# A change to a kernel

A Trainium2 kernel in raw Bass. Each change is traced through the code before it is run; then its result is given, and at the end why.

## The inputs

From the reference program:

~~~python
D_MODEL = 1024
BATCH = 1
SEQ = 512
DEPTH = 1
D_MIX = D_MODEL
N_MIXERS = 4
GROUP_W = D_MIX // N_MIXERS
HEAD_DIM = 64
N_HEADS_G = GROUP_W // HEAD_DIM
SSD_STATE = 128
SSD_CONV = 4
SSD_CHUNK = 128
RWKV_DECAY_LORA = 32
RWKV_A_LORA = 32
RWKV_GATE_LORA = 64
RWKV_GN_EPS = 64e-5
GLA_DK = GROUP_W // 2
GLA_HEAD_K = GLA_DK // N_HEADS_G
GLA_GATE_LORA = 16
GLA_GATE_TAU = 16.0
GLA_CHUNK = 64
MLSTM_CONV = 4
MLSTM_CHUNK = 64
N_EXPERTS = 32
TOP_K = 4
D_EXPERT = D_MODEL
SWIGLU_LIMIT = 7.0
SWIGLU_ALPHA = 1.702
EXPERT_BLOCK = 128
PLE_DIM = 256
DEEPNORM_ALPHA = (2 * DEPTH) ** 0.25
DEEPNORM_BETA = (8 * DEPTH) ** -0.25
LN_EPS = 1e-5
NORM_EPS = 1e-5
SSD_SPLITS = (GROUP_W, GROUP_W, SSD_STATE, SSD_STATE, N_HEADS_G)
RWKV_SPLITS = (GROUP_W, GROUP_W, GROUP_W, RWKV_DECAY_LORA, RWKV_A_LORA, RWKV_GATE_LORA)
GLA_SPLITS = (GLA_DK, GLA_DK, GROUP_W, GLA_GATE_LORA, GROUP_W)
MLSTM_SPLITS = (GROUP_W, GROUP_W, GROUP_W, N_HEADS_G, N_HEADS_G, GROUP_W)
DEPTH_2 = 2
def setup_inputs(seed=0):
    out = dict(first_inputs(seed))
    for name, value in second_inputs(seed + 1).items():
        if name != "x":
            out[name + "_2"] = value
    return out
def setup_inputs(seed=0):
    import zlib
    import numpy as np
    out = dict(_drawn_inputs(seed))
    spreads = {}
    factors = {'mlstm_i_b': 8.0,
     'da_lambda_2': 3.295,
     'da_norm_g_2': 21.443,
     'hg_lb_fwd_2': 8.0,
     'hg_lb_bwd_2': 8.0,
     'hg_norm_g_2': 29.585,
     'conv_b_2': 6.618,
     'mem_2': 3.163,
     'w_mem_kv_2': 3.192}
    for name, (base, spread) in spreads.items():
        noise = np.random.default_rng([zlib.crc32(name.encode()), seed]).standard_normal(out[name].shape)
        drawn = base * np.exp(spread * noise) if base else spread * noise
        out[name] = __import__('jax').numpy.asarray(drawn.astype(out[name].dtype))
    for name, factor in factors.items():
        out[name] = (out[name] * factor).astype(out[name].dtype)
    return out
~~~

## The kernel

This version passes the check below. Parts that the changes do not touch are left out, as marked.

~~~python
from contextlib import ExitStack, contextmanager
import numpy as np
import concourse.bass as bass
from concourse import mybir
F32 = mybir.dt.float32
I32 = mybir.dt.int32
F32R = mybir.dt.float32r
ALU = mybir.AluOpType
ACT = mybir.ActivationFunctionType
AX = mybir.AxisListType
P = 128
S = 512
# ... lines 13 to 16 left out
EXPERTS, TOP_K, FE = 32, 4, 1024
# ... lines 18 to 27 left out
GQ, GK, GV, GOG = 13, 14, 15, 17
# ... lines 29 to 47 left out
    shared, first = np.zeros((P, CONST_W), np.float32), np.zeros((P, FIRST_W), np.float32)
# ... lines 49 to 109 left out
def pack_columns(i):
    c = np.zeros((P, COLS_W), np.float32)
    for name, (o, n) in COLS.items():
# ... lines 113 to 118 left out
        elif name == "da_lambda_2":
# ... lines 120 to 138 left out
def stage(nc, *names):
    with ExitStack() as ctx:
        sems = [ctx.enter_context(nc.semaphore(n)) for n in names]
# ... lines 142 to 146 left out
def lasting(nc, *names):
    with ExitStack() as ctx:
        sems = [ctx.enter_context(nc.semaphore(n)) for n in names]
# ... lines 150 to 152 left out
class Own:
    def __init__(self, eng, sem):
        self.eng, self.sem, self.n = eng, sem, 0
    def __call__(self, ins):
        self.n += 1
        ins.then_inc(self.sem, 1)
        self.eng.wait_ge(self.sem, self.n)
# ... lines 160 to 162 left out
    def all(self):
        self.eng.wait_ge(self.sem, self.n)
class Kit:
    def __init__(self, nc, const, cols):
        self.nc, self.const, self.cols, self.first, self.mu, self.made = nc, const, cols, None, None, 0
# ... lines 168 to 185 left out
def load(K, pairs):
    nc = K.nc
    with stage(nc, "loaded") as (block, loaded):
        @block.sync
        def _(sp):
            for dst, src in pairs:
                sp.dma_start(dst, src).then_inc(loaded, 16)
            sp.wait_ge(loaded, 16 * len(pairs))
# ... lines 194 to 206 left out
def project(K, w, n_tiles, kt, high, low, n, out, residual=None, alpha=1.0, ring=4):
# ... lines 208 to 210 left out
    with ExitStack() as ctx:
# ... lines 212 to 215 left out
        with stage(nc, *[f"loaded{r}" for r in range(ring)], "high_ready", "low_ready", "product", "taken") as (block, *sems):
            loaded, (high_ready, low_ready, product, taken) = sems[:ring], sems[ring:]
            @block.sync
            def _(sp):
                for r in range(ring):
                    sp.dma_start(raw[:, r, :], w[r]).then_inc(loaded[r], 16)
                if rounds > 1:
                    with sp.Fori(1, rounds) as i:
# ... lines 224 to 227 left out
            def _(act):
# ... lines 229 to 235 left out
                if rounds > 1:
                    with act.Fori(1, rounds) as i:
                        round_of(i, False)
            @block.vector
            def _(dve):
# ... lines 241 to 249 left out
                def round_of(i, first):
                    for r in range(ring):
# ... lines 252 to 255 left out
                        elif not first:
                            take(i - 1, ring - 1)
                round_of(0, True)
                if rounds > 1:
                    with dve.Fori(1, rounds) as i:
# ... lines 261 to 263 left out
            def _(pe):
# ... lines 265 to 279 left out
                if rounds > 1:
                    with pe.Fori(1, rounds) as i:
# ... lines 282 to 332 left out
class Norm:
    def __init__(self, K, x, gain, bias, mu, spare, sq, root, sems, idle, high=None, low=None):
        self.idle = idle
        self.K, self.x, self.gain, self.bias, self.mu, self.spare, self.sq = K, x, gain, bias, mu, spare, sq
# ... lines 337 to 370 left out
    def pe_early(self, pe, last, offset):
        quarter_sums(self.K, self.spare, last)
# ... lines 373 to 481 left out
def transposes(K, items):
    nc = K.nc
    with ExitStack() as ctx:
        bank = K.ps(ctx, "bank", [P, 4, NT, P])
        with stage(nc, "turned", "taken_v", "taken_a") as (block, turned, taken_v, taken_a):
            @block.tensor
            def _(pe):
                for n, (src, dst) in enumerate(items):
                    rows, wide = src.shape[0], src.shape[1] // P
                    if n >= 4:
                        pe.wait_ge(taken_a if n % 2 else taken_v, (n - 4) // 2 + 1)
                    for j in range(wide):
# ... lines 494 to 497 left out
            def _(dve):
                for n, (src, dst) in enumerate(items):
# ... lines 500 to 503 left out
            def _(act):
                for n, (src, dst) in enumerate(items):
# ... lines 506 to 516 left out
        self.loaded, (self.w_high, self.w_low, self.product, self.taken), self.stored = sems[3:5], sems[5:9], sems[9:11]
# ... lines 518 to 569 left out
def recurrences(K, U, e, ends, g, bonus, y, memory):
    nc = K.nc
    L = [slice(c * P, (c + 1) * P) for c in range(NT)]
    MID = P // 2 - 1
# ... lines 574 to 578 left out
    with ExitStack() as ctx:
# ... lines 580 to 584 left out
        memory.wl.append(K.sb(ctx, "kv_low1", [P, D], F32R))
# ... lines 586 to 614 left out
        with stage(nc, *names, *MEMORY_SEMS) as (block, *sems):
# ... lines 616 to 648 left out
            def _(pe):
# ... lines 650 to 660 left out
                def turn(n):
# ... lines 662 to 763 left out
                turn(0)
                turn(1)
# ... lines 766 to 770 left out
                turn(2)
                turn(3)
# ... lines 773 to 776 left out
                turn(4)
                turn(5)
# ... lines 779 to 1151 left out
def opening(K, a, x, y, U, lora, gate_up, g, bonus, e):
    nc = K.nc
    L = [slice(c * P, (c + 1) * P) for c in range(NT)]
    MID = P // 2 - 1
# ... lines 1156 to 1161 left out
    with ExitStack() as c1:
# ... lines 1163 to 1167 left out
        at = K.sb(c1, "at", [P, 2, S])
# ... lines 1169 to 1191 left out
        py, pz, pzt = ([G[:, 2 * f + i, :].rearrange("p (g t) -> p g t", t=64) for i in range(2)] for f in range(3))
# ... lines 1193 to 1215 left out
        with stage(nc, *names) as (block, *sems):
# ... lines 1217 to 1241 left out
            def _(pe):
# ... lines 1243 to 1262 left out
                def lora_products():
                    pe.wait_ge(const_in, 64)
                    pe.wait_ge(th_ready, 3)
                    for f, rows in enumerate((slice(0, 32), slice(32, 64), slice(64, 128))):
# ... lines 1267 to 1281 left out
                def turn(n):
# ... lines 1283 to 1294 left out
                def pair(c):
                    if c == 0:
                        pe.wait_ge(bonus_ready, 1)
                    elif c == 1:
# ... lines 1299 to 1403 left out
                turn(0)
                turn(1)
# ... lines 1406 to 1412 left out
                for n in range(2, 6):
                    turn(n)
                tile(BEFORE, 0)
                for c in range(NT):
                    pair(c)
# ... lines 1418 to 1447 left out
            def _(act):
# ... lines 1449 to 1513 left out
                def gates_in():
# ... lines 1515 to 1517 left out
                    for k, (name, r) in enumerate((("ssd_dt_bias", ROW_DT), ("mlstm_i_b", ROW_I), ("mlstm_f_b", ROW_F))):
# ... lines 1519 to 1567 left out
            def _(dve):
# ... lines 1569 to 1597 left out
                def update(n):
# ... lines 1599 to 1609 left out
                    elif n < LAST:
# ... lines 1611 to 1616 left out
                def conv(i, back):
                    u, name, t = CONVS[i]
                    turn = U[:, GOG + i % 2, :]
                    if back == 0:
# ... lines 1621 to 1624 left out
                        step.go(nc.vector.tensor_scalar(turn, U[:, u, :], K.col(name + "_w", 12 + t), K.col(name + "_b", t), ALU.mult, ALU.add))
                    else:
                        step.all()
                        ins = nc.vector.scalar_tensor_tensor(turn[:, back:S], U[:, u, 0:S - back], K.col(name + "_w", 4 * (3 - back) + t),
                                                             turn[:, back:S], ALU.mult, ALU.add)
# ... lines 1630 to 1633 left out
                def mask_of(c, q):
# ... lines 1635 to 1637 left out
                    for odd in (0, 1):
                        last = nc.vector.tensor_tensor(pk[c % 2][q][:, 2 * odd:2 * odd + 2, :],
                                                       G[:, odd, 256:256 + 2 * P].rearrange("p (h t) -> p h t", h=2),
                                                       K.c("causal" if q else "strict").unsqueeze(1).to_broadcast([P, 2, P]), ALU.mult)
                    last.then_inc(pk_masked, 1)
# ... lines 1643 to 1652 left out
                def gates_cumulate():
# ... lines 1654 to 1659 left out
                    mid, last = by_chunk[:, :, MID:MID + 1], by_chunk[:, :, P - 1:P]
                    step.go(nc.vector.tensor_copy(decay_ends[:, :, 0:1], mid))
                    step.go(nc.vector.tensor_tensor(decay_ends[:, :, 1:2], last, mid, ALU.subtract))
                    step.go(nc.vector.tensor_copy(decay_ends[:, :, 2:3], last))
# ... lines 1664 to 1711 left out
                mid, last = runs(b)[:, :, MID:MID + 1], runs(b)[:, :, P - 1:P]
                e8 = ends[:, :, :, :].rearrange("p t c e -> p (t c) e")
                step.go(nc.vector.tensor_copy(e8[:, :, 0:1], mid))
                step.go(nc.vector.tensor_tensor(e8[:, :, 1:2], last, mid, ALU.subtract))
                step.go(nc.vector.tensor_copy(e8[:, :, 2:3], last))
# ... lines 1717 to 1792 left out
def arrival(K, a, x, y, gates, kept, saved, gain, bias):
    nc = K.nc
    with ExitStack() as ctx:
# ... lines 1796 to 1814 left out
        at = K.sb(ctx, "at", [P, NT, 8], mybir.dt.uint32)
# ... lines 1816 to 1818 left out
        one = K.sb(ctx, "onehot", [P, NT, TOP_K, EXPERTS])
# ... lines 1820 to 1829 left out
        with stage(nc, *names, *NORM_SEMS) as (block, *sems):
# ... lines 1831 to 1870 left out
            def _(pe):
# ... lines 1872 to 1903 left out
                def turn(k):
# ... lines 1905 to 1914 left out
                turn(0)
                turn(1)
# ... lines 1917 to 1920 left out
                for k in range(2, DT):
                    turn(k)
# ... lines 1923 to 1947 left out
            def _(dve):
# ... lines 1949 to 1985 left out
                for j in range(NT):
                    step.go(nc.vector.max_index(at[:, j, :], top[:, j, :], lg[:, j, :]))
                step.all()
                step(nc.vector.tensor_copy(atf[:, :, :], at[:, :, :]))
                for j in range(NT):
                    step.go(nc.vector.tensor_tensor(one[:, j, :, :], K.c("iota", P, 0, EXPERTS).unsqueeze(1).to_broadcast([P, TOP_K, EXPERTS]),
                                                    atf[:, j, 0:TOP_K].unsqueeze(2).to_broadcast([P, TOP_K, EXPERTS]), ALU.is_equal))
                dve.wait_ge(exps, 1)
                step(nc.vector.tensor_reduce(total[:, :, :], ex[:, :, :], AX.X, ALU.add))
                step(nc.vector.reciprocal(total[:, :, :], total[:, :, :]))
                step(nc.vector.tensor_tensor(ex[:, :, :], ex[:, :, :], total[:, :, :].to_broadcast([P, NT, TOP_K]), ALU.mult))
                step(nc.vector.tensor_tensor(one[:, :, :, :].rearrange("p j k e -> p (j k) e"), one[:, :, :, :].rearrange("p j k e -> p (j k) e"),
                                             ex[:, :, :].rearrange("p j k -> p (j k)").unsqueeze(2).to_broadcast([P, NT * TOP_K, EXPERTS]), ALU.mult))
                step(nc.vector.tensor_tensor(one[:, :, 0:2, :], one[:, :, 0:2, :], one[:, :, 2:4, :], ALU.add))
                step(nc.vector.tensor_tensor(gates[:, :, :], one[:, :, 0, :], one[:, :, 1, :], ALU.add))
CHUNKS = 12
CW = 2048
SLOTS = P
AHEAD = 2
HELD, RAW = 6, 8
PARTS = 4
TRASH = S
ROWS = S + SLOTS
PAIRS = 6
# ... lines 2010 to 2034 stand in the diff
    b_in, bias = a["exp_b_down"], a["bias_parts"]
    with ExitStack() as ctx:
        over = K.sb(ctx, "over", [1, 2], I32)
        few = K.sb(ctx, "few", [EXPERTS, 2])
        counted_e = K.sb(ctx, "counted_e", [EXPERTS, 1])
        rank_of = K.sb(ctx, "rank_of", [EXPERTS, 1])
        room_e = K.sb(ctx, "room_e", [EXPERTS, 1])
        pick = K.sb(ctx, "pick", [EXPERTS, EXPERTS])
        order = K.sb(ctx, "order", [1, EXPERTS], I32)
        gfirst = K.sb(ctx, "gfirst", [P, NT, 4], F32R)
        gpair = K.sb(ctx, "gpair", [P, NT, 2, 4])
        trash = K.sb(ctx, "trash", [P, 2])
        spare = K.sb(ctx, "spare", [P, 1])
        idx = K.sb(ctx, "idx", [P, 2], I32)
        back = K.sb(ctx, "back", [P, 2], I32)
        back_right = K.sb(ctx, "back_right", [P, 1], I32)
        gneg = K.sb(ctx, "gneg", [P, 2])
        top = K.sb(ctx, "top7", [P, 2])
        pos = K.sb(ctx, "pos", [P, NT, EXPERTS])
        gpart = K.sb(ctx, "gpart", [P, NT, EXPERTS, 4], F32R)
        routed = K.sb(ctx, "routed", [P, NT, EXPERTS])
        right_ones = K.sb(ctx, "right_ones", [P, HALF])
        b_down = K.sb(ctx, "b_down", [P, 2 * P])
        vc = K.sb(ctx, "vc", [P, 512])
        y = K.sb(ctx, "y", [P, 2, D])
        with ExitStack() as held:
# ... lines 2061 to 2075 left out
            with ExitStack() as parts:
                wh = K.sb(parts, "wh", [P, PARTS, CW], F32R)
                wl = K.sb(parts, "wl", [P, PARTS, CW], F32R)
            more_raw = K.sb(held, "more_raw", [P, 2 * PARTS, CW])
# ... lines 2080 to 2091 left out
        gate_rows, late_rows, spill_rows = vc[:, :], hb[0:EXPERTS, 0, :], hb[0:EXPERTS, 1, :]
        spare_raw = place_y[:, :, :].rearrange("p (a b) n -> p a (b n)", a=2)
        sel32, brow32, left_ones, right_ones = sel.bitcast(F32), brow.bitcast(F32), ones.bitcast(F32)[:, 0:HALF], right_ones[:, :]
        more, back_pick, room = y[0:EXPERTS, 0, 0:EXPERTS], y[0:EXPERTS, 0, EXPERTS:2 * EXPERTS], y[:, 0, 2 * EXPERTS:3 * EXPERTS]
        before = y[:, 0, P:2 * P - EXPERTS].rearrange("p (j e) -> p j e", j=NT - 1)
        ranked = y[:, 0, 2 * P:3 * P].rearrange("p (j e) -> p j e", j=NT)
        routed0 = y[:, 1, 0:P].rearrange("p (j e) -> p j e", j=NT)
        before0, pos_first = y[:, 1, P:P + NT - 1], y[:, 1, P + NT:P + 2 * NT]
        place_first = pu[:, 0, 0:NT]
        left_rows, right_rows = y[:, 0, 3 * P:3 * P + 1], y[:, 0, 3 * P + 1:3 * P + 2]
        late = sg[:, 0:P].rearrange("p (j e) -> p j e", j=NT)
        with stage(nc, *[f"loaded{r}" for r in range(RAW)], *[f"more_loaded{r}" for r in range(2 * PARTS)], "pair_gates", "first_mask", "first_placed", "first_high", "picked", "rank_made", "ranks_ready", "order_made", "order_ready", "back_made", "back_ready", "late_mixed", "mask_ready", "placed", "few_ready", "number_ready", "g_high", "copied", "gates_turned",
                   "gates_taken", "late_ready", "late_turned", "late_taken", "spilled", "counted", "cleared", "step_done", "down_in", "over_ready", "bias_in", "w_high", "w_low", "used", "relu", "sigmoid",
                   "h_ready", "own", "turned", "t_high", "t_low", "sel_ready", "slots_ready", "idx_ready", "gathered",
                   "x_turned", "rows_high", "rows_low", "y_ready", "scattered", "trash_ready", "ones_ready", "spared", "issued", "returned", "paid",
                   "down_made", "down_added", *REST_SEMS, *EMBED_SEMS, *NORM_SEMS) as (block, *sems):
            loaded, more_loaded = sems[:RAW], sems[RAW:RAW + 2 * PARTS]
            n_own = len(sems) - len(REST_SEMS) - len(EMBED_SEMS) - len(NORM_SEMS)
            (pair_gates, first_mask, first_placed, first_high, picked, rank_made, ranks_ready, order_made, order_ready, back_made, back_ready, late_mixed, mask_ready, placed, few_ready, number_ready, g_high, copied, gates_turned, gates_taken, late_ready, late_turned, late_taken, spilled, counted,
             cleared, step_done, down_in, over_ready, bias_in, w_high, w_low, used, relu, sigmoid, h_ready, own, turned, t_high, t_low, sel_ready, slots_ready,
             idx_ready, gathered, x_turned, x_high, x_low, y_ready, scattered, trash_ready, ones_ready, spared, issued, returned, paid, down_made, down_added) = sems[RAW + 2 * PARTS:n_own]
            n_rest = n_own + len(REST_SEMS)
            rest = RestOfExperts(K, ctx, sems[n_own:n_rest], over, over_ready, a["mixture_in"], w, a["exp_b_gu"], spill, x, pu, pd)
            ple = Embedding(K, ctx, sems[n_rest:], a, x, gain, shift, [pu[:, 0, :], pu[:, 1, :]], [pu[:, 2, :], pu[:, 3, :], pt[:, :]],
                            pd[:, 0, :], pd[:, 1, :])
# ... lines 2117 to 2135 stand in the diff
            def _(sp):
                def expert_at(rank):
                    return sp.value_load(order[0:1, bass.ds(rank, 1)], min_val=0, max_val=EXPERTS - 1)
                def chunk_in(e, m, slot):
                    to, arrived, _ = slot
                    sp.dma_start(to, w[bass.ds(e, 1), m, :, :].rearrange("a p n -> (a p) n")).then_inc(arrived, 16)
                def unit(n, following):
                    if n.pair:
                        left, right = expert_at(n.rank), expert_at(n.rank + 1)
                        for c in range(2 * CHUNKS):
                            if c < RAW:
# ... lines 2147 to 2154 stand in the diff
                        return
# ... lines 2156 to 2162 stand in the diff
                    if n.first:
                        sp.wait_ge(order_ready, 1)
                sp.dma_start(b_down[:, :], b_in).then_inc(down_in, 16)
                all_units(sp, unit)
                sp.wait_ge(spilled, 16)
                sp.wait_ge(saved, 16)
                sp.wait_ge(w_low, (WIDE - 1) * CHUNKS + 7)
                ple.sync_proj(sp)
                sp.wait_ge(w_low, (WIDE - 1) * CHUNKS + 8)
                ple.sync_p(sp)
                rest.sync(sp, used)
                sp.wait_ge(used, (UNITS - 1) * CHUNKS + 8)
                for n in range(3):
                    ple.sync_gate(sp, n)
                sp.wait_ge(scattered, (UNITS + PAIRS) * 16)
                ple.sync_y(sp)
                for n in range(3, DT):
                    ple.sync_gate(sp, n)
            @block.gpsimd
            def _(pool):
                def bias_rows(rank, row, first=False):
                    e = 0 if first else pool.value_load(order[0:1, bass.ds(rank, 1)], min_val=0, max_val=EXPERTS - 1)
                    for g in range(4):
                        pool.dma_start(brow[32 * g + row:32 * g + row + 2, :].bitcast(F32),
                                       bias[bass.ds(e, 1), :, g * 512:(g + 1) * 512].rearrange("a b n -> (a b) n")).then_inc(bias_in, 16)
                def bias_of(n):
                    bias_rows(n.rank, 0, n.first)
                    if n.pair:
                        bias_rows(n.rank + 1, 2)
# ... lines 2192 to 2196 left out
                def scatter_rows(rows, odd):
                    n = rows.shape[0]
                    pool.indirect_dma_start(y_rows, bass.IndirectOffsetOnAxis(rows, 0), y[0:n, odd, :], None,
                                            bounds_check=S - 1, oob_is_err=False, compute_op=ALU.add).then_inc(scattered, 16)
                def scatter(n):
                    pool.wait_ge(y_ready, n.at * 2)
                    pool.sem_inc(issued, 1)
                    scatter_rows(back[0:HALF if n.behind else SLOTS, 1 - n.odd:2 - n.odd], 1 - n.odd)
                def scatter_right(n):
                    pool.wait_ge(scattered, (n.at + n.pairs - 1) * 16)
                    pool.sem_inc(issued, 1)
                    scatter_rows(back_right[:, :], 1 - n.odd)
                def unit(n, following):
                    if n.first:
                        gather(0, 0)
                        pool.wait_ge(ones_ready, 5)
                        bias_of(n)
                        pool.wait_ge(late_taken, 2)
                        pool.dma_start(spill, spill_rows).then_inc(spilled, 16)
                        pool.wait_ge(order_ready, 1)
                        pool.wait_ge(x_low, 2)
                    else:
                        scatter(n)
                    if not n.last:
                        if not n.first:
                            pool.wait_ge(x_low, n.at * 2 + 2)
                        gather(n.at + 1, 1 - n.odd)
                        if n.behind:
                            scatter_right(n)
                        pool.wait_ge(used, n.at * CHUNKS + 2)
                        pool.sem_inc(issued, 1)
                        bias_of(following)
                    if not n.first:
                        pool.wait_ge(scattered, (n.at + n.pairs) * 16)
                        pool.sem_inc(returned, 1)
                pool.sem_inc(returned, 2)
                nc.gpsimd.memset(back_right[0:HALF, :], TRASH).then_inc(cleared, 1)
                nc.gpsimd.memset(rows[:, :], 0.0).then_inc(cleared, 1)
                pool.wait_ge(cleared, 2)
                pool.wait_ge(kept, 16 * NT)
                all_units(pool, unit)
                scatter(Unit(UNITS, WIDE, 0, 0, 0, PAIRS, 0, 0))
                pool.wait_ge(scattered, (UNITS + PAIRS) * 16)
                pool.sem_inc(returned, 1)
            @block.tensor
            def _(pe):
                def slots(n):
                    pe.wait_ge(sel_ready, n.at + 1)
                    if n.pair:
                        pe.wait_ge(pair_gates, n.rank + 2)
                    for part in range(2 if n.pair else 1):
                        o = slice(HALF * part, HALF * part + HALF) if n.pair else slice(0, SLOTS)
                        for j in range(NT):
                            mm = nc.tensor.matmul(pslot[o, 0:4], (sel32 if n.pair else sel)[:, j, o],
                                                  gpair[:, j, part, :] if n.pair else gfirst[:, j, :] if n.first else gpart[:, j, bass.ds(n.rank, 1), :].rearrange("p a b -> p (a b)"),
                                                  start=(j == 0), stop=(j == NT - 1))
# ... lines 2253 to 2260 left out
                def turn(n, c):
# ... lines 2262 to 2269 left out
                def biases(n):
                    pe.wait_ge(bias_in, n.bias)
                    pe.wait_ge(x_low, n.at * 2 + 2)
                    for g in range(4):
                        r = slice(32 * g, 32 * g + 32)
                        if n.pair:
# ... lines 2276 to 2284 left out
                def between(n, following, m, kk):
                    if (m, kk) == ((6, 1) if n.pair else (5, 1)):
                        turn(n, 0)
                    if (m, kk) == (9, 0):
                        turn(n, 1)
                    if not n.last and kk == 3:
                        if m == 2:
                            slots(following)
                        if m in (8, 9):
                            turn_x(following, m - 8)
                def wide_chunk(n, following, m):
                    kh, g = halves(m)
                    pe.wait_ge(w_low, n.wide * CHUNKS + (m + 1))
                    ready(n, m, g, kh)
                    o, lh, ll = (pu[:, g, :], Xh, Xl) if m < 8 else (pd[:, g, :], hh, hl)
                    for kk in range(4):
                        k = 4 * kh + kk
                        c = slice(kk * 512, (kk + 1) * 512)
                        end = kh == 1 and kk == 3
                        nc.tensor.matmul(o, lh[:, k, :], wh[:, m % PARTS, c], start=(m >= 8 and kh == 0 and kk == 0), stop=False)
                        nc.tensor.matmul(o, lh[:, k, :], wl[:, m % PARTS, c], start=False, stop=False)
                        mm = nc.tensor.matmul(o, ll[:, k, :], wh[:, m % PARTS, c], start=False, stop=end)
                        if kk == 3:
                            mm.then_inc(used, 1)
                        between(n, following, m, kk)
                def pair_chunk(n, following, m):
# ... lines 2311 to 2317 left out
                    for kk in range(4):
                        k = 4 * kh + kk
                        c = slice(kk * 512, (kk + 1) * 512)
                        begin, end = m >= 8 and kh == 0 and kk == 0, kh == 1 and kk == 3
                        nc.tensor.matmul(o[0:HALF, :], lh[:, k, 0:HALF], left[:, c], start=begin, stop=end)
                        mm = nc.tensor.matmul(o[HALF:SLOTS, :], lh[:, k, HALF:SLOTS], right[:, c], start=begin, stop=end)
                        if kk == 3:
                            mm.then_inc(used, 1)
                        between(n, following, m, kk)
                def unit(n, following):
                    biases(n)
                    for m in range(CHUNKS):
                        if n.pair:
                            pair_chunk(n, following, m)
                        else:
                            wide_chunk(n, following, m)
                first = Unit(0, 0, EXPERTS - 1, 64, 0, 0, 0, 0, first=True)
# ... lines 2335 to 2372 left out
                nc.tensor.matmul(number, few[:, 0:1], K.c("ones", EXPERTS, 0, 2), start=True, stop=True).then_inc(number_ready, 1)
                pe.wait_ge(back_ready, 1)
                output_bias(3)
                pe.wait_ge(late_taken, 1)
                nc.tensor.matmul(late_back, back_pick, late_rows, start=True, stop=True).then_inc(late_mixed, 1)
                for i in range(4, DT):
                    pe.wait_ge(down_added, i - 3)
                    output_bias(i)
                K.keep_busy(pu[:, 3, :], 512)
                pe.wait_ge(over_ready, 1)
                pe.wait_ge(late_taken, 2)
                turn_x(first, 0)
                turn_x(first, 1)
                K.keep_busy(pu[:, 3, :], 512)
                pe.wait_ge(ones_ready, 5)
                pe.wait_ge(down_added, 5)
                all_units(pe, unit)
                rest.tensor(pe, y_ready)
                ple.tensor(pe)
            @block.scalar
            def _(act):
                def high_part(n, m):
                    piece, arrived, count = slot_of(n, m)
                    act.wait_ge(arrived, count)
# ... lines 2397 to 2403 stand in the diff
                def weighted(at, odd, d):
                    act.wait_ge(used, at * CHUNKS + (11 + d))
                    if d == 0:
                        act.wait_ge(returned, at + 1)
                        act.wait_ge(paid, at * 2 + 2)
                    nc.scalar.activation(y[:, odd, d * 512:(d + 1) * 512], pd[:, d, :], ACT.Copy, scale=gneg[:, odd:odd + 1]).then_inc(y_ready, 1)
                def gate(n, c):
                    act.wait_ge(used, n.at * CHUNKS + (4 * c + 2))
                    nc.scalar.activation(rl[:, :], pu[:, 2 * c, :], ACT.Relu, scale=-1.0, bias=top[:, 0:1]).then_inc(relu, 1)
                    act.wait_ge(relu, n.at * 2 + (c + 1))
                    nc.scalar.activation(sg[:, :], rl[:, :], ACT.Sigmoid, scale=-SWIGLU_ALPHA, bias=top[:, 1:2]).then_inc(sigmoid, 1)
                def turned_part(at, c, pair):
                    act.wait_ge(turned, at * 2 + (c + 1))
                    src = pt[:, :].rearrange("p (a b) -> p a b", a=4)
                    if pair:
                        nc.scalar.activation(h32[:, 4 * c:4 * c + 4, :], src, ACT.Copy).then_inc(t_low, 1)
                    else:
                        nc.scalar.activation(hh[:, 4 * c:4 * c + 4, :], src, ACT.Copy).then_inc(t_high, 1)
                def x_part(n, half):
                    act.wait_ge(x_turned, n.at * 2 + (half + 1))
                    src = px[:, half, :].rearrange("p (a b) -> p a b", a=4)
                    if n.pair:
                        nc.scalar.activation(X32[:, 4 * half:4 * half + 4, :], src, ACT.Copy).then_inc(x_low, 1)
                    else:
                        nc.scalar.activation(Xh[:, 4 * half:4 * half + 4, :], src, ACT.Copy).then_inc(x_high, 1)
                def unit(n, following):
                    for m in range(CHUNKS):
                        if not n.pair and (not n.first or m >= 2):
                            high_part(n, m)
                        if not n.first:
                            if m == 0 and not n.behind:
                                turned_part(n.at - 1, 1, False)
                                x_part(n, 0)
                                x_part(n, 1)
                            if m in (2, 3):
                                weighted(n.at - 1, 1 - n.odd, m - 2)
                        if m in (5, 9):
                            gate(n, (m - 5) // 4)
                        if m == 8:
                            turned_part(n.at, 0, n.pair)
                    if n.pair:
                        turned_part(n.at, 1, True)
                        x_part(following, 0)
                        x_part(following, 1)
# ... lines 2448 to 2454 left out
                start = Unit(0, 0, EXPERTS - 1, 64, 0, 0, 0, 0, first=True)
# ... lines 2456 to 2464 left out
                all_units(act, unit)
                turned_part(UNITS - 1, 1, False)
                ple.scalar_p(act)
                act.wait_ge(w_low, (WIDE - 1) * CHUNKS + 10)
                ple.scalar_proj(act)
                for d in (0, 1):
                    weighted(UNITS - 1, 1, d)
# ... lines 2472 to 2474 left out
            def _(dve):
# ... lines 2476 to 2479 left out
                def low_part(n, m):
                    dve.wait_ge(w_high, n.wide * CHUNKS + (m + 1))
                    nc.vector.tensor_tensor(wl[:, m % PARTS, :], slot_of(n, m)[0], wh[:, m % PARTS, :], ALU.subtract).then_inc(w_low, 1)
# ... lines 2483 to 2485 left out
                def valued(n, c):
                    dve.wait_ge(used, n.at * CHUNKS + (4 * c + 4))
# ... lines 2488 to 2490 left out
                def turned_low(wide, c):
                    dve.wait_ge(t_high, wide * 2 + (c + 1))
                    nc.vector.tensor_tensor(hl[:, 4 * c:4 * c + 4, :], pt[:, :].rearrange("p (a b) -> p a b", a=4),
                                            hh[:, 4 * c:4 * c + 4, :], ALU.subtract).then_inc(t_low, 1)
                def x_part(n, half):
                    dve.wait_ge(x_high, n.wide * 2 + (half + 1))
                    nc.vector.tensor_tensor(Xl[:, 4 * half:4 * half + 4, :], px[:, half, :].rearrange("p (a b) -> p a b", a=4),
                                            Xh[:, 4 * half:4 * half + 4, :], ALU.subtract).then_inc(x_low, 1)
                def select(n):
                    if not n.first:
                        dve.wait_ge(slots_ready, n.at)
                    if n.pair:
                        nc.vector.tensor_copy(gpair[:, :, :, :], gpart.bitcast(F32)[:, :, bass.ds(n.rank, 2), :]).then_inc(pair_gates, 2)
                        nc.vector.tensor_tensor(sel[:, :, :].rearrange("p j (a s) -> p j a s", a=2),
                                                K.c("iota", P, 0, HALF).unsqueeze(1).unsqueeze(1).to_broadcast([P, NT, 2, HALF]),
                                                pos[:, :, bass.ds(n.rank, 2)].unsqueeze(3).to_broadcast([P, NT, 2, HALF]),
                                                ALU.is_equal).then_inc(sel_ready, 1)
                    elif n.first:
                        nc.vector.tensor_tensor(sel[:, :, :], K.c("iota").unsqueeze(1).to_broadcast([P, NT, SLOTS]),
                                                pos_first.unsqueeze(2).to_broadcast([P, NT, SLOTS]), ALU.is_equal).then_inc(sel_ready, 1)
                    else:
                        nc.vector.tensor_tensor(sel[:, :, :], K.c("iota").unsqueeze(1).to_broadcast([P, NT, SLOTS]),
                                                pos[:, :, bass.ds(n.rank, 1)].to_broadcast([P, NT, SLOTS]), ALU.is_equal).then_inc(sel_ready, 1)
# ... lines 2514 to 2518 left out
                def pay(at, odd, pair=False):
# ... lines 2520 to 2522 left out
                    if pair:
                        nc.vector.tensor_copy(back_right[HALF:SLOTS, :], idx[HALF:SLOTS, odd:odd + 1])
                    nc.vector.tensor_copy(back[:, odd:odd + 1], idx[:, odd:odd + 1]).then_inc(paid, 1)
                def unit(n, following):
                    for m in range(CHUNKS):
                        if m == 0 and not n.first and not n.behind:
                            turned_low(n.wide - 1 if not n.pair else n.wide, 1)
                        if m == 0 and n.behind:
                            x_part(n, 0)
                            x_part(n, 1)
                        if not n.pair and (not n.first or m >= 2):
                            low_part(n, m)
                        if n.first and m in (2, 3, 4):
                            add_down(m + 3)
                        if n.first and m == 6:
                            dve.wait_ge(spilled, 16)
                        if m == 0 and not n.first and not n.pair and not n.behind:
                            x_part(n, 0)
                            x_part(n, 1)
                        if not n.last:
                            if m == 2:
                                select(following)
                            if m == 5:
                                index(following.at, 1 - n.odd)
                            if m == 8 and n.pair:
                                pay(following.at, 1 - n.odd, following.pair)
                        if m in (5, 9):
                            gated(n, (m - 5) // 4)
                        if m in (6, 10):
                            valued(n, (m - 6) // 4)
                        if m == 8 and not n.pair:
                            turned_low(n.wide, 0)
                    if not n.last and not n.pair:
                        pay(following.at, 1 - n.odd, following.pair)
                step = Own(dve, step_done)
                start = Unit(0, 0, EXPERTS - 1, 64, 0, 0, 0, 0, first=True)
# ... lines 2559 to 2600 left out
                nc.vector.tensor_copy(order[:, :], order_row).then_inc(order_ready, 1)
                step.go(nc.vector.memset(room[:, 0:FEW], float(HALF)))
                step.go(nc.vector.memset(room[:, FEW:EXPERTS], float(SLOTS)))
# ... lines 2604 to 2614 left out
                step(nc.vector.tensor_scalar(room_e[:, :], rank_of[:, :], float(FEW), float(-HALF), ALU.is_lt, ALU.mult))
# ... lines 2616 to 2632 left out
                all_units(dve, unit)
                turned_low(WIDE - 1, 1)
                ple.vector_p(dve)
                ple.vector_proj(dve)
                rest.vector(dve, used)
                dve.wait_ge(used, UNITS * CHUNKS)
# ... lines 2639 to 2641 left out
class RestOfExperts:
    def __init__(self, K, ctx, sems, over, over_ready, x_in, w, bias, late, out, pu, pd):
        self.nc, self.over, self.over_ready, self.x_in, self.w, self.bias, self.late, self.out, self.pd = K.nc, over, over_ready, x_in, w, bias, late, out, pd
        self.pg, self.pv = pu[:, 0:2, :], pu[:, 2:4, :]
        (self.ones_ready, self.x_loaded, self.loaded, self.up, self.clipped, self.sigmoid, self.value, self.glu, self.down, self.added) = sems
# ... lines 2647 to 2656 left out
    def some(self, eng):
        eng.wait_ge(self.over_ready, 1)
        return eng.If(eng.value_load(self.over[0:1, 0:1]) > 0)
    def done(self, eng):
        eng.wait_ge(self.added, EXPERTS * DT + 2)
    def sync(self, sp, used):
        with self.some(sp):
            sp.wait_ge(used, UNITS * CHUNKS)
            sp.dma_start(self.x[:, :, :], self.x_in).then_inc(self.x_loaded, 16)
            with sp.Fori(0, EXPERTS) as e:
# ... lines 2667 to 2675 left out
    def tensor(self, pe, y_ready):
        nc, wt = self.nc, self.wt
        with self.some(pe):
            pe.wait_ge(y_ready, UNITS * 2)
            pe.wait_ge(self.ones_ready, 1)
            pe.wait_ge(self.x_loaded, 16)
            with pe.Fori(0, EXPERTS) as e:
                for j in range(FJ):
                    if j % 4 == 0:
                        pe.wait_ge(self.loaded, e * (16 * CHUNKS + 32) + (16 * j + 96))
# ... lines 2686 to 2695 left out
                pe.wait_ge(self.loaded, e * (16 * CHUNKS + 32) + (16 * CHUNKS + 32))
# ... lines 2697 to 2705 left out
    def scalar(self, act):
        with self.some(act):
            with act.Fori(0, EXPERTS) as e:
# ... lines 2709 to 2712 left out
    def vector(self, dve, used):
        nc, gt, vl, value = self.nc, self.gt, self.vl, self.value
        with self.some(dve):
            dve.wait_ge(used, UNITS * CHUNKS)
# ... lines 2717 to 2719 left out
            with dve.Fori(0, EXPERTS) as e:
                dve.wait_ge(self.loaded, e * (16 * CHUNKS + 32) + 96)
# ... lines 2722 to 2742 left out
class Embedding:
# ... lines 2744 to 2762 left out
        self.y_in, self.loaded = sems[:NT], sems[NT:NT + 3]
# ... lines 2764 to 2778 left out
    def tensor(self, pe):
# ... lines 2780 to 2793 left out
        def turn(k):
# ... lines 2795 to 2822 left out
        for k in range(DT):
            turn(k)
# ... lines 2825 to 2898 left out
def first_block(K, a, x, outer):
    nc = K.nc
    with ExitStack() as ctx:
# ... lines 2902 to 2904 left out
        with ExitStack() as c2:
# ... lines 2906 to 2913 left out
            U = K.sb(c2, "U", [P, U_TILES, S])
            K.first = K.sb(c2, "first", [P, FIRST_W])
# ... lines 2916 to 2930 left out
FIRST_TILES = 3
# ... lines 2932 to 2939 left out
def mixers(K, a, layer, x, cs, sn, gain, bias):
# ... lines 2941 to 2943 left out
    with ExitStack() as ctx:
# ... lines 2945 to 2950 left out
        with ExitStack() as c1:
# ... lines 2952 to 3026 left out
            def order(d):
# ... lines 3028 to 3030 left out
            def query_side(ap, i, d):
                return ap.rearrange("p g (n two m) -> p g n two m", two=2, m=half_of(i))[:, :, :, 0 if d else 1, :]
            def masked(mask, i, d, wide):
                m = mask.bitcast(I32).rearrange("p (n two m) -> p n two m", two=2, m=half_of(i))[:, :, 0 if d else 1, :]
                return m.unsqueeze(1).to_broadcast([P, wide, 64 // half_of(i), half_of(i)])
# ... lines 3036 to 3046 left out
            with stage(nc, *names) as (block, *sems):
# ... lines 3048 to 3095 left out
                def _(pe):
                    def room_for(n):
                        if n >= 31:
                            pe.wait_ge(taken, n)
                        elif n >= 2:
# ... lines 3101 to 3198 left out
                    def contributions(d):
                        pe.wait_ge(k_taken, 4 * d + 4)
                        for i in range(3):
                            c = order(d)[i]
# ... lines 3203 to 3207 left out
                    def chunk(d, i):
                        c = order(d)[i]
# ... lines 3210 to 3269 left out
                    def turn(n):
# ... lines 3271 to 3297 left out
                    def d_means(heads):
# ... lines 3299 to 3305 left out
                        for i, h in enumerate(heads):
# ... lines 3307 to 3313 left out
                    def out_unit(i, between=None):
# ... lines 3315 to 3318 left out
                        if f == 0:
# ... lines 3320 to 3323 left out
                            elif t in (0, 2):
# ... lines 3325 to 3438 left out
                    for n in range(16):
                        if n + 2 < 16:
                            scores(n + 2)
                        turn(n)
# ... lines 3443 to 3721 left out
                def _(dve):
# ... lines 3723 to 3772 left out
                    def far(d, i):
# ... lines 3774 to 3776 left out
                        wide = bb[:, :, pivot:pivot + 1].to_broadcast([P, H * S // (2 * half), half])
# ... lines 3778 to 3782 left out
                        nc.vector.tensor_tensor(zz[:, :, qs], bb[:, :, qs], wide, ALU.subtract).then_inc(offset, 1)
                        nc.vector.tensor_tensor(zz[:, :, ks], wide, bb[:, :, ks], ALU.subtract).then_inc(offset, 1)
# ... lines 3785 to 3815 left out
                    def to_end(d):
                        bb = blocks(b, P)
                        end = 0 if d else P - 1
                        dve.wait_ge(matched, 14 * d + 12)
                        nc.vector.tensor_copy(ends[:, :, :].rearrange("p h n -> p (h n)").unsqueeze(2), bb[:, :, end:end + 1]).then_inc(offset, 1)
                        nc.vector.tensor_tensor(blocks(z[2], P), bb[:, :, end:end + 1].to_broadcast([P, H * NT, P]), bb, ALU.subtract).then_inc(offset, 1)
# ... lines 3822 to 3826 left out
                    def state(d, i):
                        c = order(d)[i]
# ... lines 3829 to 3839 left out
                    def put(i):
                        c = order(1)[i]
# ... lines 3842 to 3899 left out
                    for i, name in enumerate(("hg_lb_fwd_2", "hg_lb_bwd_2")):
# ... lines 3901 to 4062 left out
                    for i in range(5, len(OUT_UNITS)):
# ... lines 4064 to 4070 left out
                        elif OUT_UNITS[i - 1][1]:
# ... lines 4072 to 4079 left out
            K.ahead = list(zip(next_raw, next_high))
def feed_forward(K, a, layer, x, gain, bias):
# ... lines 4082 to 4085 left out
    UP = 2 * FT
    UNITS = UP + 2 * DT
    with ExitStack() as ctx:
# ... lines 4089 to 4104 left out
        with stage(nc, "loaded0", "loaded1", "loaded2", "high_ready", "low_ready", "product", "centre", "sides", "silu", "full", "done",
# ... lines 4106 to 4112 left out
            following = FIRST_TILES if layer == 0 else 0
            def width(u):
                return DT * P if u < UP or u >= UNITS else PART * P
# ... lines 4116 to 4123 left out
            def _(sp):
                for u in range(FIRST_TILES, UNITS + following):
                    if u >= 6:
                        sp.wait_ge(low_ready, u - 2)
                    if u >= UNITS:
                        src = a["w_in_2"][layer + 1][TILE_AT[u - UNITS]]
                    elif u < UP:
# ... lines 4131 to 4198 left out
            def _(act):
# ... lines 4200 to 4206 left out
                def next_part(i):
                    u = UNITS + i
                    act.wait_ge(loaded[u % 3], 16 * (u // 3))
                    if i == 2:
                        act.wait_ge(product, UNITS - 1)
# ... lines 4212 to 4231 left out
                for u in range(UP + 2, UNITS):
                    high_part(u)
                early.act_warm(act)
                for i in range(following - 1):
# ... lines 4236 to 4238 left out
                if following:
# ... lines 4240 to 4242 left out
            def _(dve):
# ... lines 4244 to 4289 left out
                dve.wait_ge(product, UNITS)
# ... lines 4291 to 4304 left out
def pack_experts(gu, down):
    up = gu.reshape(EXPERTS, 2, 4, P, 2, 2, 512).transpose(0, 5, 4, 1, 3, 2, 6)
    dn = down.reshape(EXPERTS, 2, 4, P, 2, 512).transpose(0, 1, 4, 3, 2, 5)
    w = np.empty((EXPERTS, CHUNKS, P, CW), gu.dtype)
# ... lines 4309 to 4361 left out
~~~

## The check

Each version is built for the chip and then run in the instruction-level simulator with its race detector on. The run must end, and the outputs must be finite and agree with the reference within bounds. A version can fail by a data race, a semaphore race, a deadlock, NaN or inf, wrong values, a read of memory that it has not written, or a refusal by the build. The simulator fills memory that was never written with NaN and refuses most reads of bytes that still belong to an earlier tile. The race detector takes semaphore waits and drains, with what follows from them, as order. Queue order serves between TensorE's matmuls and transposes, except in the row-tile case below; on another engine it does not order a compute instruction's write after an earlier compute instruction's read, whatever the distance. It also counts as data races, when nothing orders them, two engines on one PSUM bank and 32-partition quadrant, reads included; two matmuls from different row tiles of one tiling mode into one bank and quadrant; and two Pool instructions in which different Q7 cores both read or both write the same 16 partitions, the cores being counted from each operand's start partition. A wait on an engine's compute instruction covers its earlier compute instructions. Most reads of SBUF or PSUM bytes last written under another tensor's name are refused, padding included.

## Change 1, to the kernel above

~~~diff
--- before.py
+++ after.py
@@ -2010,25 +2010,35 @@
 FEW, WIDE = 2 * PAIRS, EXPERTS - 2 * PAIRS
 UNITS = WIDE + PAIRS
 HALF = SLOTS // 2
+TURNS = 2
 class Unit:
     def __init__(self, at, wide, rank, bias, odd, pairs, turn, off, pair=False, behind=False, first=False, last=False):
         self.at, self.wide, self.rank, self.bias, self.odd, self.pairs, self.turn, self.off, self.pair = at, wide, rank, bias, odd, pairs, turn, off, pair
         self.behind, self.first, self.last = behind, first, last
 def all_units(eng, unit):
     one, two = 64, 128
-    unit(Unit(0, 0, EXPERTS - 1, one, 0, 0, 0, 0, first=True), Unit(1, 1, FEW, 2 * one, 1, 0, 0, 12))
-    with eng.Fori(0, PAIRS) as i:
-        u, l, b = i * 4, i * 3, i * (3 * one + two)
-        a0 = Unit(u + 1, l + 1, l + FEW, b + 2 * one, 1, i, i, 12)
-        a1 = Unit(u + 2, l + 1, i * 2, b + (2 * one + two), 0, i, i, 24, pair=True)
-        a2 = Unit(u + 3, l + 2, l + (FEW + 1), b + (3 * one + two), 1, i + 1, i, 36, behind=True)
-        a3 = Unit(u + 4, l + 3, l + (FEW + 2), b + (4 * one + two), 0, i + 1, i, 48)
-        a4 = Unit(u + 5, l + 4, l + (FEW + 3), b + (5 * one + two), 1, i + 1, i, 60)
-        unit(a0, a1)
-        unit(a1, a2)
-        unit(a2, a3)
-        unit(a3, a4)
-    unit(Unit(UNITS - 1, WIDE - 1, EXPERTS - 2, one + (3 * one + two) * PAIRS + one, 1, PAIRS, PAIRS, 12, last=True), None)
+    def at_place(order, i, at, wide, pairs, bias, off):
+        units = []
+        for k, pair in enumerate(order):
+            bias += two if pair else one
+            wide += 0 if pair else 1
+            rank = pairs * 2 if pair else wide + (FEW - 1)
+            units.append(Unit(at + k, wide, rank, bias, (k + 1) % 2, pairs, i, off, pair=pair, behind=k > 0 and order[k - 1]))
+            pairs += 1 if pair else 0
+            off += RAW if pair else CHUNKS
+        return units
+    first = Unit(0, 0, EXPERTS - 1, one, 0, 0, 0, 0, first=True)
+    turn = ([True] + [False] * 4) * 2
+    end = [True, False, False, True, False]
+    unit(first, at_place(turn, 0, 1, 0, 0, one, CHUNKS)[0])
+    with eng.Fori(0, TURNS) as i:
+        units = at_place(turn + [True], i, i * 10 + 1, i * 8, i * 2, i * (8 * one + 2 * two) + one, CHUNKS)
+        for n, following in zip(units, units[1:]):
+            unit(n, following)
+    units = at_place(end, TURNS, TURNS * 10 + 1, TURNS * 8, TURNS * 2, TURNS * (8 * one + 2 * two) + one, CHUNKS)
+    units[-1].last = True
+    for n, following in zip(units, units[1:] + [None]):
+        unit(n, following)
 def mixture(K, a, x, place_y, gates, kept, saved, gain, shift):
     nc = K.nc
     w, spill, x_rows, y_rows = a["exp_w"], a["expert_rows"], a["x_rows"], a["y_rows"]
@@ -2117,19 +2127,12 @@
             def slot_of(n, c):
                 v = (n.off + c) % RAW
                 where = raw[:, v, :] if v < HELD else spare_raw[:, v - HELD, :]
-                return where, loaded[v], n.turn * 96 + (16 * ((n.off + c) // RAW) + 16)
+                return where, loaded[v], n.turn * 224 + (16 * ((n.off + c) // RAW) + 16)
             def pair_slot(n, c):
-                w = [0, 4, 1, 5, 2, 6, 3, 7]
                 if c < RAW:
                     return slot_of(n, c)
-                if c < RAW + 2 * PARTS:
-                    v = w[c - RAW]
-                    again = v % PARTS >= 2
-                    return more_raw[:, v, :], more_loaded[v], (n.pairs * 32 + 16) if again else (n.pairs * 16 + 16)
-                if c < RAW + 2 * PARTS + 4:
-                    return slot_of(n, c - 2 * PARTS)
-                v = w[c - RAW - 2 * PARTS]
-                return more_raw[:, v, :], more_loaded[v], n.pairs * 32 + 32
+                v = (c % 2) * PARTS + c // 2 % PARTS
+                return more_raw[:, v, :], more_loaded[v], n.pairs * 32 + (32 if c >= RAW + 2 * PARTS else 16)
             def halves(m):
                 return (m % 2, m // 2) if m < 8 else ((m - 8) // 2, m % 2)
             @block.sync
@@ -2147,8 +2150,6 @@
                                 sp.wait_ge(w_low, n.wide * CHUNKS + (c + CHUNKS - RAW + 1))
                             elif c < RAW + 2 * PARTS:
                                 sp.wait_ge(used, n.at * CHUNKS + ((c - RAW) // 2 + 1 - PARTS))
-                            elif c < RAW + 2 * PARTS + 4:
-                                sp.wait_ge(used, n.at * CHUNKS + ((c - RAW - 2 * PARTS) // 2 + 1))
                             else:
                                 sp.wait_ge(used, n.at * CHUNKS + (c // 2 - 3))
                             chunk_in(right if c % 2 else left, c // 2, pair_slot(n, c))
@@ -2156,7 +2157,7 @@
                     e = 0 if n.first else expert_at(n.rank)
                     for m in range(CHUNKS):
                         if m < RAW and n.behind:
-                            sp.wait_ge(used, n.at * CHUNKS + ((m // 2 + 3 if m < 4 else m // 2 + 7) - CHUNKS))
+                            sp.wait_ge(used, n.at * CHUNKS + (m // 2 + 1 - CHUNKS))
                         elif m >= RAW or not n.first:
                             sp.wait_ge(w_low, n.wide * CHUNKS + (m - RAW + 1))
                         chunk_in(e, m, slot_of(n, m))
@@ -2397,7 +2398,7 @@
                     if m >= PARTS:
                         act.wait_ge(used, n.at * CHUNKS + (m - PARTS + 1))
                     elif n.behind:
-                        act.wait_ge(used, n.at * CHUNKS + ((5, 6, 11, 12)[m] - CHUNKS))
+                        act.wait_ge(used, n.at * CHUNKS + (m + 9 - CHUNKS))
                     elif not n.first:
                         act.wait_ge(used, n.at * CHUNKS + (m - PARTS + 1))
                     nc.scalar.activation(wh[:, m % PARTS, :], piece, ACT.Copy).then_inc(w_high, 1)
~~~

### Trace

1. Hunks in order.
 - `all_units`: the six-turn loop of four units becomes two turns of ten, plus a tail of five. Unit fields (`at`, `wide`, `rank`, `bias`, `odd`, `pairs`, `off`, `behind`) now come from `at_place`.
 - `slot_of`: 96 becomes 224 in the `loaded[v]` count. `pair_slot`: chunks from 8 on go to `more_raw`, with a new slot and a new `more_loaded` count.
 - SP, pair branch: the `elif c < RAW + 2 * PARTS + 4` wait is removed.
 - SP, wide branch: new `used` count for `n.behind`.
 - ACT `high_part`: new `used` count for `n.behind`, guarding `wh`.

2. Do the unit totals agree with the constants? `PAIRS = 6`, WIDE = 20 and UNITS = 26. The first unit is one. Two turns of `[True] + [False] * 4` twice give 20 units (4 pairs, 16 wide). `end = [True, False, False, True, False]` gives 5 (2 pairs, 3 wide). The sum is 26 units, 6 pairs and 20 wide.

3. Fields by hand.
 - Turn 0, k=0: pair, at 1, wide 0 (index of the last wide unit), rank 0, bias 64+128=192, odd 1, off 12.
 - k=1: at 2, wide 1, rank 12, bias 256, pairs 1, off 20, behind.
 - Turn 1 starts at 11, wide 8, pairs 2, bias 64+768.
 - The tail starts at 21, wide 16, pairs 4. Its k=3 is a pair at 24 with rank 10. Its k=4 is at 25, wide 19, rank 30, pairs 6, off 12+8+12+12+8=52.
 - Each `bias_rows` posts 64, so 8·64+2·128 per turn matches. The extra eleventh unit of a turn equals the next turn's first. These counts close.

4. `slot_of`. A turn consumes 2·8+8·12=112 slots, 14 per buffer, hence 224, and 112 is a multiple of 8. The last unit has 52%8=4. The old last unit had 12%8=4, so the tail meets the same slots.

5. `more_raw` and its neighbours. Is a buffer overwritten while read? It is allocated after the `parts` stack closes, so it takes the place of `wh` and `wl`. New slot: `(c % 2) * PARTS + c // 2 % PARTS`. For c=8 (m=4): slot 0, waiting `used` at·12−3, the preceding unit's chunk 8, which read `wh[0]` and `wl[0]`. For c=15: slot 7, waiting at·12. For c=16 (m=8): slot 0 again, waiting at·12+5, which is chunk 4, the previous tenant. For c=23: slot 7, waiting at·12+8, chunk 7. Counts are +16 and then +32 per pair, 32 per pair in all. The second DMA on a semaphore goes out only after the first one's data was consumed, so the counts cannot mix. Closed by those `used` waits.

6. Raw slots around a pair. Pair chunk c<8 replaces chunk c+4 of the preceding wide unit: the wait is `w_low` wide·12+c+5, exact. A behind unit's m<8 replaces pair entry c=m, read in pair chunk m//2: the wait is `used` (at−1)·12+m//2+1, exact. `high_part` of a behind unit writes `wh[m]`, last read by pair chunk m+8: the wait is (at−1)·12+m+9, exact. DVE's `wl` write follows `w_high`, and so inherits it.

7. The first unit is now followed by a pair. `slots(following)` waits `pair_gates` ≥ 2; `select` posts 2. SP waits `order_ready` at the end of the first unit before `expert_at`. ACT's m==0 branch takes `turned_part(0, 1, False)` and `x_part`; DVE takes `turned_low(n.wide, 1)` with wide 0. DVE's preparation of `gpart` and `pos` is partly left out, but printed lines show no new gap.

8. The last unit is new in kind. `behind=k > 0 and order[k - 1]` with `order[3]` True makes unit 25 behind, and `units[-1].last = True` also makes it last. The old last unit was not behind. Who then scatters the last pair's right half? Pool code: `if not n.last:` encloses the gather and also `if n.behind: scatter_right(n)`. So for unit 25 `scatter_right` is skipped.

9. Count `scattered`. `scatter(n)` runs for at=1 to 25: 25 DMAs. `scatter_right` runs for behind units that are not last: at 2, 7, 12, 17 and 22, making 5. Total 30, so the semaphore tops out at 480 when unit 25 reaches `pool.wait_ge(scattered, (n.at + n.pairs) * 16)`, which is (25+6)·16=496. A middle trip for contrast: at 7, pairs 2, 7 scatters plus 2 right ones give 9·16=144, equal to the wait. Could another line add the missing 16? The only further scatter is `scatter(Unit(UNITS, ...))`, after `all_units` on the same Pool queue, behind the blocked wait. No other printed line increments `scattered`.

10. Consequences. SP later waits `scattered` at (UNITS + PAIRS)·16 = 512, also unreachable. ACT's final `weighted(25, ...)` needs `returned` ≥ 26: 2 at the start plus one from each of units 1 to 24 gives 26, so ACT goes on, as do PE and DVE up to whatever needs Pool or SP. Pool itself can never proceed.

11. Weighing. The slot, count and reuse changes close with exact waits, the riskiest being the `more_raw` refill, closed by `used` at·12 + (c//2 − 3). The certain fault, on every schedule, is the Pool wait for 496 when at most 480 can arrive, the last pair's right scatter having been lost under `if not n.last`. A race in the tail through unseen lines is only possible. The forecast is that the run stops with Pool, then SP, waiting for ever.

Verdict before the run: it deadlocks (chance of passing: 3 in 100).

### Result

The version deadlocked.

~~~text
DeadlockException: Deadlock detected!
simulate(): machine quiescent with 61 timeline(s) still parked — deadlock:
  core 0 I-11867: parked on SemWait { wait: SyncWait { sync_type: semaphore, id: 185, ant_name: Some("y_in0"), wait_mode: sem_ge_imm, wait_value: Some(16), wait_reg: None }, receive_overhead_ns: 29 }
  core 0 I-13487: parked on SemWait { wait: SyncWait { sync_type: semaphore, id: 201, ant_name: Some("y_added"), wait_mode: sem_ge_imm, wait_value: Some(1), wait_reg: None },
~~~

## Trying a fix

Steps 8 and 9 found this: unit 25 is last and behind, so `if not n.last:` skips `scatter_right` and `scattered` stays at 480, below 496. The parked `y_in0` and `y_added` waits likely follow from SP's unmet 512. The message's remaining timelines are cut.

~~~diff
--- before.py
+++ after.py
@@ -2228,4 +2228,6 @@
                         pool.sem_inc(issued, 1)
                         bias_of(following)
+                    elif n.behind:
+                        scatter_right(n)
                     if not n.first:
                         pool.wait_ge(scattered, (n.at + n.pairs) * 16)
~~~

`scatter_right` for unit 25 waits for 480, which 25 plain and 5 right scatters supply, and adds the missing 16. The wait for 496 passes and the final scatter reaches 512. It reads `y[:, 0, :]`, while the last `weighted` writes half 1. The extra `issued` increment follows the earlier ones on Pool's queue. A fault hidden by the deadlock, likely in left-out tail lines, is the remaining risk. Chance of passing: 86 in 100.

The patched version passed the check.

The run confirms the missing right scatter: Pool's last wait ends and no second fault shows in the simulator; the patched version was not run on a chip. The patch cures the fault, restoring the last pair's right half without undoing a line of the change. The added DMA waits for the earlier scatters, as the other right scatters do. No other printed place needs the same mend.

## Why change 1 failed

The rule comes from the code: a `wait_ge` ends only if enough increments are issued, and the wait's formula counted one whose issue stood under `if not n.last:`. Before the change only `a2` was `behind`, and it was never last.

A chip would hang as well (not run): the count is unreachable on any schedule, and the Trainium skill's page on debugging hangs lists unsatisfiable semaphore waits as a cause.

The trace in hindsight. Steps 8 and 9 decided it, and both hold. The patched version keeps the refilled `more_raw` slots and the first unit's new neighbour, so those doubts are settled for the simulator only. Step 7 rested partly on left-out lines for `gpart` and `pos`. Step 10 left open where PE and DVE stop, which the printed part of the message does not settle.

To carry over. When a change reorders units so that the last one takes on a role it never had, check each block guarded by `not n.last` for work that role owes, and recount the semaphore's increments against the last unit's wait.
